# A change to a kernel

A Trainium2 kernel in Tile for eight cores. Each change is traced through the code before it is run; then its result is given, and at the end why.

## The inputs

From the reference program:

~~~python
D_MODEL = 1024
BATCH = 1
SEQ = 256
DEPTH = 2
POOL_WINDOWS = (2, 4, 8, 16)
POOL_GROUP_DIM = D_MODEL // 8
POOL_WIDTH = POOL_GROUP_DIM * len(POOL_WINDOWS)
ATTN_HEADS = 8
ATTN_HEAD_DIM = 64
ATTN_WIDTH = ATTN_HEADS * ATTN_HEAD_DIM
DILATED_BRANCHES = ((128, 1), (512, 4), (2048, 16))
ATTN_BLOCK = 128
EVEN_IN_WIDTH = POOL_WIDTH + 3 * ATTN_WIDTH
MIX_WIDTH = POOL_WIDTH + ATTN_WIDTH
SSM_EXPAND = 2
SSM_INNER = SSM_EXPAND * D_MODEL
SSM_HEAD_DIM = 64
SSM_HEADS = SSM_INNER // SSM_HEAD_DIM
SSM_GROUPS = 8
SSM_STATE = 128
SSM_CONV = 4
SSM_CHUNK = 128
SSM_CONV_DIM = SSM_INNER + 2 * SSM_GROUPS * SSM_STATE
SSM_IN_WIDTH = SSM_INNER + SSM_CONV_DIM + SSM_HEADS
PEER_HEADS = 8
PEER_N_KEYS = 128
PEER_N_EXPERTS = PEER_N_KEYS * PEER_N_KEYS
PEER_KEY_DIM = 256
PEER_HALF = PEER_KEY_DIM // 2
PEER_TOPK = 16
PEER_TOKEN_BLOCK = 128
PEER_V_SCALE = PEER_HEADS ** -0.5
N_EVEN = (DEPTH + 1) // 2
N_ODD = DEPTH // 2
EPS = 1e-6
~~~

The reference program's inputs, by name, type and shape, before any split over the cores:

~~~text
x: bfloat16 [1, 256, 1024]
attn_norm: bfloat16 [2, 1024]
ffn_norm: bfloat16 [2, 1024]
even_w_in: bfloat16 [1, 1024, 2048]
pool_w: bfloat16 [1, 4, 128, 128]
pool_scale: bfloat16 [1, 512]
q_gain: bfloat16 [1, 64]
k_gain: bfloat16 [1, 64]
even_w_out: bfloat16 [1, 1024, 1024]
ssm_w_in: bfloat16 [1, 1024, 6176]
conv_w: bfloat16 [1, 4, 4096]
conv_b: bfloat16 [1, 4096]
dt_bias: bfloat16 [1, 32]
a_log: bfloat16 [1, 32]
d_skip: bfloat16 [1, 32]
gate_gain: bfloat16 [1, 2048]
ssm_w_out: bfloat16 [1, 2048, 1024]
peer_w_q: bfloat16 [2, 1024, 2048]
peer_sub_keys: bfloat16 [2, 2, 128, 128]
peer_u: bfloat16 [2, 16384, 1024]
peer_v: bfloat16 [2, 16384, 1024]
~~~

## The kernel

This version passes the check below. Parts that the changes do not touch are left out, as marked.

~~~python
import numpy as np
import ml_dtypes
from concourse import mybir
import concourse.bass as bass
AX = ("core_a", "core_b", "hbm")
BF = mybir.dt.bfloat16
FH = mybir.dt.float16
F32 = mybir.dt.float32
I32 = mybir.dt.int32
OP = mybir.AluOpType
ACT = mybir.ActivationFunctionType
ALL = [list(range(8))]
EPS = 1e-6
ENGS = {mybir.EngineType.PE, mybir.EngineType.Activation, mybir.EngineType.DVE, mybir.EngineType.Pool, mybir.EngineType.SP}
DBG = None
def input_shard_spec():
    return {
        "pool_w": (None, ("core_a", "core_b"), "hbm", None),
        "pool_scale": (None, ("core_a", "core_b")),
        "dt_bias": (None, AX),
        "a_log": (None, AX),
        "d_skip": (None, AX),
# ... lines 23 to 67 left out
def kernel(tc, ins, outs):
    nc = tc.nc
    V, A, P, T, SP = nc.vector, nc.scalar, nc.gpsimd, nc.tensor, nc.sync
# ... lines 71 to 75 left out
    with ExitStack() as es:
# ... lines 77 to 80 left out
        def acc(shape=(128, 512), dt=F32):
            return psA.tile(list(shape), dt, name="acc", tag="acc")
        def mmt(shape=(128, 512), dt=F32):
            return psB.tile(list(shape), dt, name="mmt", tag="mmt")
# ... lines 85 to 88 left out
        rA = [pr.tile([128, 1024], FH, name=f"rA{i}") for i in range(4)]
        rH = [[pr.tile([128, 8, 128], FH, name=f"rH{i}{a}") for a in range(2)] for i in range(3)]
        rO = [pr.tile([128, 1024], BF, name=f"rO{i}") for i in range(2)]
        rI = [pr.tile([128, 48], FH, name=f"rI{i}") for i in range(4)]
        rG = [pr.tile([128, 8, 256], FH, name=f"rG{i}") for i in range(2)]
        shared = rA + rH[0] + rH[1] + rH[2] + rO + rI + rG
        cc = es.enter_context(tc.collective(replica_groups=ALL, shared_outs=[t[:] for t in shared], sems=40))
        semi = iter(cc.sems)
        trig = {}
        SYNC = mybir.DependencyInfo(mybir.DependencyClass.Sync, mybir.DependencyReason.DATA)
        def xfer(name, dst, src, **kw):
            s = next(semi)
            inc = cc.remote_dma_broadcast_einops(dst, src, remote_sem=s, **kw)
            trig[name] = cc.last_trigger
            cc.wait_inc(s, inc, acquire=[dst])
        def gate(dma, name):
            if name:
                t = trig[name] if isinstance(name, str) else name
                tc.add_manual_dep(dma.ins, getattr(t, "ins", t).name, SYNC, reason="dma turn")
        es.enter_context(tc.manual_schedule(engines=ENGS))
        def phase(name):
            cm = tc.sbuf_pool(name=name, bufs=1, reuse_waits="tile")
            return cm, cm.__enter__()
        m0cm, m0 = phase("m0")
        g3 = pw.tile([128, 3, 8], BF, name="g3")
        gA0 = m0.tile([128, 8], BF, name="gA0")
        ct = pw.tile([128, 384 + 768 + 256], mybir.dt.uint16, name="ct")
        idt = pw.tile([128, 128], mybir.dt.uint16, name="idt")
        xt = [m0.tile([128, 1024], BF, name=f"xt{a}") for a in range(2)]
# ... lines 118 to 122 left out
        w0 = m0.tile([128, 8, 4, 64], BF, name="w0")
# ... lines 124 to 127 left out
        vrB = pw.tile([32, 128], BF, name="vrB")
# ... lines 129 to 142 left out
        ht = m0.tile([128, 1152], mybir.dt.uint16, name="ht")
# ... lines 144 to 146 left out
        pwt = m0.tile([64, 128], BF, name="pwt")
        SP.dma_start(out=pwt[:], in_=ins["pool_w"][0, 0])
        wo_g = m0.tile([128, 1024], BF, name="wo_g")
        SP.dma_start(out=wo_g[:], in_=ins["even_w_out"][0, bass.ds((pid // 2) * 128, 128), :])
        wo_h = m0.tile([128, 1024], BF, name="wo_h")
        SP.dma_start(out=wo_h[64:128, :], in_=ins["even_w_out"][0, bass.ds(pid * 64 + 512, 64), :])
        xo = m0.tile([32, 1024], BF, name="xo")
        for a in range(2):
            SP.dma_start(out=xo[a * 16:(a + 1) * 16, :], in_=ins["x"][0, bass.ds(pid * 16 + a * 128, 16), :])
        u_tiles = {}
        u_next = {0: 0, 1: 0}
        u_pe = set()
        UT = {}
        VV = {}
        lands = {}
        def load_u(layer, j0, n, g, land=None, dve=True):
            t = None
            if land is not None:
                t = lands.get((layer, land))
                if t is None:
                    t = lands[layer, land] = puv.tile([128, 4, 1024], BF, name=f"v{land}", tag=f"v{land}")
            off = (j0 - 6) % 4
            for i in range(0, n, 2):
                if land is None:
                    t = pu.tile([128, 2, 1024], BF, name="un", tag="un")
                o = off + i if land is not None else 0
                gi = g[i // 2] if isinstance(g, list) else g
                if dve:
                    src = ins["peer_u"][layer, (j0 + i) * 128:(j0 + i + 2) * 128].rearrange("(e p) (b c) -> b p e c", p=32, b=4)
                    for b in range(4):
                        gate(SP.dma_start(out=t[32 * b:32 * b + 32, o:o + 2].rearrange("p j (e c) -> p (j e) c", e=4), in_=src[b]), gi)
                else:
                    src = ins["peer_u"][layer].rearrange("(j p) d -> p j d", p=128)
                    gate(SP.dma_start(out=t[:, o:o + 2], in_=src[:, j0 + i:j0 + i + 2]), gi)
                for q in range(2):
                    u_tiles[layer, j0 + i + q] = (t, o + q)
        def load_v(layer, q, g):
            src = ins["peer_v"][layer].rearrange("(j p) d -> p j d", p=128)
            v_ = puv.tile([128, 4, 1024], BF, name=f"v{q}", tag=f"v{q}")
            gate(SP.dma_start(out=v_[:], in_=src[:, 4 * q:4 * q + 4]), g)
            VV[layer, q] = v_
        pend = []
        def fill_pe(layer, n):
            for _ in range(n):
                j = u_next[layer]
                if j >= 16:
                    return
                u_next[layer] += 1
                if j % 4 == 0:
                    UT[layer, j // 4] = puv.tile([128, 4, 8, 128], BF, name=f"ut{j // 4}", tag=f"ut{j // 4}")
                pt = psT.tile([128, 8, 128], BF, name="pt", tag="pt")
                un, uj = u_tiles[layer, j]
                uv = un[:, uj].rearrange("e (p k) -> e k p", k=8)
                for k in range(8):
                    T.transpose(pt[:, k], uv[:, k], identb)
                u_pe.add((layer, j))
                pend.append((UT[layer, j // 4][:, j % 4], pt))
        def fill_dve(layer, n):
            for _ in range(n):
                j = u_next[layer]
                u_next[layer] += 1
                if j % 4 == 0:
                    UT[layer, j // 4] = puv.tile([128, 4, 8, 128], BF, name=f"ut{j // 4}", tag=f"ut{j // 4}")
                un, uj = u_tiles[layer, j]
                src = un[:, uj].bitcast(F32).rearrange("p (e i q) -> p q e i", e=4, q=4)
                V.transpose(UT[layer, j // 4][:, j % 4].rearrange("p k e -> p (k e)").bitcast(F32).rearrange("p (q e i) -> p q e i", q=4, e=4), src)
        def ut(layer, j, k):
            t = UT[layer, j // 4][:, j % 4]
            if (layer, j) in u_pe:
                return t[:, k]
            return t.rearrange("p k e -> p (k e)").rearrange("p (q e h) -> p q h e", q=4, h=2)[:, k // 2, k % 2]
        def fill_ev(eng):
            for e in eng:
                if not pend:
                    return
                dst, pt = pend.pop(0)
                if e == "A":
                    A.copy(dst, pt[:])
                else:
                    V.tensor_copy(dst, pt[:])
        def fill(layer, n, eng="AV"):
            for i in range(n):
                fill_pe(layer, 1)
                fill_ev(eng[i % len(eng)])
        wqs = [pw.tile([128, 8, 256], BF, name="wq0", tag="wq")]
        kr = pw.tile([128, 4, 128], BF, name="kr")
        SP.dma_start(out=wqs[0][:], in_=ins["peer_w_q"][0].rearrange("(p k) e -> p k e", k=8))
        SP.dma_start(out=kr[:], in_=ins["peer_sub_keys"].rearrange("l i k e -> k (l i) e"))
        load_u(0, 0, 6, "", dve=False)
        vr2 = pw.tile([32, 128], BF, name="vr2")
        V.memset(vr2[:], 0.0)
        wx = pw.tile([128, 8, 512], BF, name="wx")
        wz = pw.tile([128, 8, 260], BF, name="wz")
        wso = pw.tile([128, 2, 1024], BF, name="wso")
        hp = pw.tile([128, 3, 4], BF, name="hp")
        wsrc = ins["ssm_w_in"][0].rearrange("(p k) e -> p k e", k=8)
        def load_ssm_small():
            for i, nm in enumerate(("dt_bias", "a_log", "d_skip")):
                SP.dma_start(out=hp[:, i], in_=ins[nm][:, :].to_broadcast([128, 4]))
            for s in range(4):
                off = pid * 256 + s * 128 if s < 2 else pid * 128 + (2048 if s == 2 else 3072)
                SP.dma_start(out=vr2[4 * s:4 * s + 4, :], in_=ins["conv_w"][0, :, bass.ds(off, 128)])
                SP.dma_start(out=vr2[16 + s:17 + s, :], in_=ins["conv_b"][:, bass.ds(off, 128)])
            SP.dma_start(out=vr2[20:22, :], in_=ins["gate_gain"].rearrange("o (k p) -> (o k) p", p=128))
        def load_ssm_in(i, g):
            if i == 0:
                gate(SP.dma_start(out=wz[:, :, 256:260], in_=wsrc[:, :, bass.ds(pid * 4 + 6144, 4)]), g)
                gate(SP.dma_start(out=wx[:, :, 256:384], in_=wsrc[:, :, bass.ds(pid * 128 + 4096, 128)]), g)
            elif i == 1:
                gate(SP.dma_start(out=wx[:, :, 384:512], in_=wsrc[:, :, bass.ds(pid * 128 + 5120, 128)]), g)
            elif i == 2:
                gate(SP.dma_start(out=wx[:, :, 0:256], in_=wsrc[:, :, bass.ds(pid * 256 + 2048, 256)]), g)
            else:
                gate(SP.dma_start(out=wz[:, :, 0:256], in_=wsrc[:, :, bass.ds(pid * 256, 256)]), g)
        def load_wso(g):
            gate(SP.dma_start(out=wso[:], in_=ins["ssm_w_out"][0].rearrange("(c p) d -> p c d", p=128)), g)
        def load_wq1(g):
            wqs.append(pw.tile([128, 8, 256], BF, name="wq1", tag="wq"))
            gate(SP.dma_start(out=wqs[1][:], in_=ins["peer_w_q"][1].rearrange("(p k) e -> p k e", k=8)), g)
        wz0 = m0.tile([128, 512], BF, name="wz0")
        V.memset(wz0[:], 0.0)
        def warm(n, late=False):
            wps = acc()
            for _ in range(n):
                T.matmul(wps[:], ones16 if late else wz0[:, 0:128], c16[:, 0:4].rearrange("p c f -> p (c f)") if late else wz0[:], start=True, stop=True)
        warm(7)
        epsc = pw.tile([128, 1], F32, name="epsc")
        V.memset(epsc[:], EPS)
        ssq = m0.tile([128, 2], F32, name="ssq")
        junk = m0.tile([128, 1024], BF, name="junk")
        xg = m0.tile([128, 2, 8, 128], FH, name="xg")
        rx = m0.tile([128, 2], F32, name="rx")
        kk = m0.tile([128, 2, 64], F32, name="kk")
        lnx = m0.tile([128, 2], F32, name="lnx")
        gAf = m0.tile([128, 8], F32, name="gAf")
# ... lines 282 to 297 left out
        av = m0.tile([128, 2, 2, 64], FH, name="av")
        qkn = m0.tile([128, 2, 2, 64], FH, name="qkn")
        sq2 = m0.tile([128, 4], F32, name="sq2")
        lq = m0.tile([128, 4], F32, name="lq")
        rq = m0.tile([128, 4], F32, name="rq")
        rqx = m0.tile([128, 4], F32, name="rqx")
        junk2 = m0.tile([128, 64], BF, name="junk2")
        junk3 = m0.tile([128, 64], BF, name="junk3")
        vt = pw.tile([128, 32], F32, name="vt")
        gq = pw.tile([64, 1], F32, name="gq")
# ... lines 308 to 320 left out
        pwT = m0.tile([128, 64], FH, name="pwT")
        wcat = m0.tile([128, 1024], FH, name="wcat")
        P.tensor_copy(wcat[64:128, :], wo_h[64:128, :])
        qT = m0.tile([64, 256], FH, name="qT")
        kT = m0.tile([64, 256], FH, name="kT")
# ... lines 326 to 338 left out
        warm(2)
        T.matmul(wps2[0][:], pwT[:], wo_g[:, 0:512], start=True, stop=True)
        A.copy(wcat[0:64, 0:512], wps2[0][:])
        for a in range(2):
            V.tensor_tensor(qkn[:, a], prj[a][:, 1:3], rqx[:, 2 * a:2 * a + 2].unsqueeze(2).to_broadcast([128, 2, 64]), op=OP.mult)
            for i in range(2):
                T.transpose(pqk[:, i, a * 128:(a + 1) * 128], qkn[:, a, i], ident)
        T.matmul(wps2[1][:], pwT[:], wo_g[:, 512:1024], start=True, stop=True)
        V.tensor_scalar_mul(qT[:], pqk[:, 0], gq[:, 0:1])
        A.copy(kT[:], pqk[:, 1])
# ... lines 349 to 351 left out
        sc = [acc((128, 128)), acc((128, 256))]
        T.matmul(sc[0][:], qT[:, 0:128], kT[:, 0:128], start=True, stop=True)
        T.matmul(sc[1][:], qT[:, 128:256], kT[:], start=True, stop=True)
        catp = acc((128, 256))
        T.matmul(catp[0:64, :], av[:, 0, 0], pm[:, 0:256], start=True, stop=False)
        T.matmul(catp[0:64, 128:256], av[:, 1, 0], pm[:, 256:384], start=False, stop=True)
        warm(2)
        sb = [m0.tile([128, 128], F32, name="sb0"), m0.tile([128, 256], F32, name="sb1")]
        mx = m0.tile([128, 2], F32, name="mx")
        nmx = m0.tile([128, 2], F32, name="nmx")
        pr_t = [m0.tile([128, 128], FH, name="pr0"), m0.tile([128, 256], FH, name="pr1")]
        lsum = m0.tile([128, 2], F32, name="lsum")
        rl = m0.tile([128, 2], F32, name="rl")
        dg = m0.tile([128, 2, 128], FH, name="dg")
        pTp = [acc((128, 128)), acc((128, 256))]
        pT = [m0.tile([128, 128], FH, name="pT0"), m0.tile([128, 256], FH, name="pT1")]
        catT = [m0.tile([128, 128], FH, name=f"catT{a}") for a in range(2)]
        def soft_max(a):
            V.tensor_reduce(mx[:, a:a + 1], sb[a][:], axis=mybir.AxisListType.X, op=OP.max)
            V.tensor_scalar_mul(nmx[:, a:a + 1], mx[:, a:a + 1], -1.0)
            A.activation(pr_t[a][:], sb[a][:], ACT.Exp, bias=nmx[:, a:a + 1], accum_out=lsum[:, a:a + 1])
        def soft_norm(a):
            V.reciprocal(rl[:, a:a + 1], lsum[:, a:a + 1])
            V.tensor_scalar_mul(dg[:, a], ident, rl[:, a:a + 1])
            for b in range(a + 1):
                T.matmul(pTp[a][:, b * 128:(b + 1) * 128], pr_t[a][:, b * 128:(b + 1) * 128], dg[:, a], start=True, stop=True)
            A.copy(pT[a][:], pTp[a][:])
        def soft_out(a):
            for b in range(a + 1):
                T.matmul(catp[64:128, a * 128:(a + 1) * 128], av[:, b, 1], pT[a][:, b * 128:(b + 1) * 128], start=(b == 0), stop=(b == a))
            V.tensor_copy(catT[a][:], catp[:, a * 128:(a + 1) * 128])
        kTs = pw.tile([128, 4, 128], BF, name="kTs")
# ... lines 384 to 397 left out
        A.activation(pr_t[1][:], sb[1][:], ACT.Exp, bias=nmx[:, 1:2], accum_out=lsum[:, 1:2])
        T.matmul(pTp[0][:], pr_t[0][:], dg[:, 0], start=True, stop=True)
        A.copy(pT[0][:], pTp[0][:])
        warm(1)
        V.reciprocal(rl[:, 1:2], lsum[:, 1:2])
        V.tensor_scalar_mul(dg[:, 1], ident, rl[:, 1:2])
        def cat(a):
            for b in range(a + 1):
                T.matmul(catp[64:128, a * 128:(a + 1) * 128], av[:, b, 1], pT[a][:, b * 128:(b + 1) * 128], start=(b == 0), stop=(b == a))
        cat(0)
        V.tensor_copy(catT[0][:], catp[:, 0:128])
        for b in range(2):
            T.matmul(pTp[1][:, b * 128:(b + 1) * 128], pr_t[1][:, b * 128:(b + 1) * 128], dg[:, 1], start=True, stop=True)
        A.copy(pT[1][:], pTp[1][:])
        A.copy(kTs[:], kps[:])
        def send_half(name, ps2, rcv):
            sn = pn.tile([128, 1024], FH, name="sn", tag="sn")
            V.tensor_copy(sn[:, 0:512], ps2[0][:])
            A.copy(sn[:, 512:1024], ps2[1][:])
            xfer(name, rcv[:], sn[:], rearrange="R (S i) f -> S (R i) f")
        gn = pw.tile([128, 3, 8], F32, name="gn")
        h = [pw.tile([128, 8, 16], F32, name=f"h{a}") for a in range(2)]
        fill_pe(0, 1)
        for a in range(2):
            ps2 = [acc(), acc()]
            for hf in range(2):
                mm_half = T.matmul(ps2[hf][:], catT[a][:], wcat[:, hf * 512:(hf + 1) * 512], start=True, stop=True)
            if a == 0:
                cat(1)
# ... lines 427 to 432 left out
            if a == 0:
                V.tensor_copy(catT[1][:], catp[:, 128:256])
        load_u(0, 6, 2, mm_half, land=0, dve=False)
        V.tensor_copy(gn[:], g3[:])
        for a in range(2):
            V.tensor_copy(h[a][:], hps[:, 0:256].rearrange("p (k t) -> p k t", k=8)[:, :, a * 16:(a + 1) * 16])
        fill_ev("A")
        m0cm.__exit__(None, None, None)
        pk_ = es.enter_context(tc.sbuf_pool(name="pk_", bufs=1, reuse_waits="tile"))
        def reduce_half(a, rcv):
            ps = mmt((128, 8, 16))
            rv = rcv[:].rearrange("t (p k) -> t k p", k=8)
            for k in range(8):
                T.matmul(ps[:, k], rv[:, k], sel, start=True, stop=True)
            V.tensor_tensor(h[a][:], ps[:], h[a][:], op=OP.add)
        def rsqrt_dve(*jobs):
            w = [[pn.tile([128, n], dt, name=f"{nm}{n}") for nm, dt in (("nv", F32), ("nyi", I32), ("ntt", F32))] for _, _, n, _ in jobs]
            for (v, yi, tt), (dst, ssum, n, scale) in zip(w, jobs):
                V.tensor_scalar(v[:], ssum, scale, EPS, op0=OP.mult, op1=OP.add)
            for v, yi, tt in w:
                V.tensor_scalar(yi[:], v[:].bitcast(I32), -0.5, float(0x5F3759DF), op0=OP.mult, op1=OP.add)
            for it in range(2):
                for v, yi, tt in w:
                    V.tensor_tensor(tt[:], yi[:].bitcast(F32), yi[:].bitcast(F32), op=OP.mult)
                for v, yi, tt in w:
                    V.scalar_tensor_tensor(tt[:], tt[:], -0.5, v[:], op0=OP.mult, op1=OP.mult)
                for (v, yi, tt), (dst, ssum, n, scale) in zip(w, jobs):
                    V.scalar_tensor_tensor(dst if it == 1 else yi[:].bitcast(F32), tt[:], 1.5, yi[:].bitcast(F32), op0=OP.add, op1=OP.mult)
        def rn_a(a, rcv, goff):
            reduce_half(a, rcv)
            sq = pn.tile([128, 8, 16], BF, name="sq")
            A.activation(sq[:], h[a][:], ACT.Square)
            g = gn[:, goff]
            hg = pn.tile([128, 8, 16], F32, name="hg")
            V.tensor_tensor(hg[:], h[a][:], g.unsqueeze(2).to_broadcast([128, 8, 16]), op=OP.mult)
            return sq, hg
        def rn_ss(st):
            sq, hg = st
            ps = mmt((128, 16))
            for k in range(8):
                T.matmul(ps[:], onesb, sq[:, k], start=(k == 0), stop=(k == 7))
            rr = pn.tile([128, 16], F32, name="rr")
            return rr, ps
        def rn_gather(name, hg, rr, dst):
            hn = pn.tile([128, 8, 16], FH, name="hn")
            trig["e" + name] = V.tensor_tensor(hn[:], hg[:], rr[:].unsqueeze(1).to_broadcast([128, 8, 16]), op=OP.mult)
            xfer(name, dst[:], hn[:].rearrange("p k t -> p (k t)"), repeat="R p f -> S p R f")
        def rn_b(name, st, dst, newton=False):
            rr, ps = rn_ss(st)
            if newton:
                rsqrt_dve((rr[:], ps[:], 16, 1.0 / 1024))
            else:
                lr = pn.tile([128, 16], F32, name="lr")
                A.activation(lr[:], ps[:], ACT.Ln, scale=1.0 / 1024, bias=epsc[:])
                A.activation(rr[:], lr[:], ACT.Exp, scale=-0.5)
            rn_gather(name, st[1], rr, dst)
        def evr(t):
            return t[:].rearrange("p r (k i) -> p k r i", k=8)
        act = {}
        def front_q(layer, a, eng="V"):
            ev = evr(rH[0 if layer == 0 else 2][a])
            qTs = pk_.tile([128, 2, 128], FH, name=f"qTs{a}", tag=f"qTs{a}")
            ps = mmt((128, 2, 8, 16))
            for hf in range(2):
                for k in range(8):
                    T.matmul(ps[:, hf], wqs[layer][:, k, hf * 128:(hf + 1) * 128], ev[:, k], start=(k == 0), stop=(k == 7))
            A.copy(qTs[:, 0], ps[:, 0].rearrange("p r i -> p (r i)"))
            (A.copy if eng == "A" else V.tensor_copy)(qTs[:, 1], ps[:, 1].rearrange("p r i -> p (r i)"))
            return qTs
        def front_s(layer, qTs):
            s_ps = acc((128, 2, 128))
            for hf in range(2):
                T.matmul(s_ps[:, hf], qTs[:, hf], kTs[:, layer * 2 + hf], start=True, stop=True)
            return s_ps
        def pt_tile(shape, dt, name):
            return pk_.tile(shape, dt, name=name, tag=name)
        def topk_g(sc_ps, sfx):
            tv = pt_tile([128, 2, 16], F32, "tv" + sfx)
            se = pt_tile([128, 2, 128], I32, "se" + sfx)
            V.scalar_tensor_tensor(se[:], sc_ps[:].bitcast(I32), -128,
                                   ioi.unsqueeze(1).to_broadcast([128, 2, 128]), op0=OP.bitwise_and, op1=OP.bitwise_or)
            yield
            for l in range(2):
                V.max(tv[:, l, 0:8], se[:, l].bitcast(F32))
            yield
            for l in range(2):
                V.match_replace(se[:, l].bitcast(F32), tv[:, l, 0:8], se[:, l].bitcast(F32), -3.0e38)
            yield
            for l in range(2):
                V.max(tv[:, l, 8:16], se[:, l].bitcast(F32))
            yield
            span = pt_tile([128, 2], F32, "span" + sfx)
            V.tensor_tensor(span[:], tv[:, :, 0], tv[:, :, 15], op=OP.subtract)
            dd = pt_tile([128, 2, 16], F32, "dd" + sfx)
            V.tensor_tensor(dd[:], tv[:], tv[:, :, 0:1].to_broadcast([128, 2, 16]), op=OP.subtract)
            yield
            inv = pt_tile([128, 1], F32, "inv" + sfx)
            V.tensor_tensor(inv[:], span[:, 0:1], span[:, 1:2], op=OP.min)
            ti = pt_tile([128, 2, 16], I32, "ti" + sfx)
            tvi = tv[:].bitcast(I32)
            V.tensor_scalar(ti[:, 0], tvi[:, 0], 127, 7, op0=OP.bitwise_and, op1=OP.logical_shift_left)
            yield
            V.tensor_scalar(inv[:], inv[:], 1e-25, 1.0 / 32768, op0=OP.max, op1=OP.mult)
            V.tensor_scalar(ti[:, 1], tvi[:, 1], 127, None, op0=OP.bitwise_and)
            yield
            scl = pt_tile([128, 1], F32, "scl" + sfx)
            V.reciprocal(scl[:], inv[:])
            yield
            qi = pt_tile([128, 2, 16], I32, "qi" + sfx)
            V.tensor_scalar(dd[:], dd[:], scl[:], -40960.0, op0=OP.mult, op1=OP.max)
            yield
            V.tensor_scalar(qi[:], dd[:], 65000.0, None, op0=OP.add)
            yield
            pk = pt_tile([128, 2, 16], I32, "pk" + sfx)
            V.scalar_tensor_tensor(pk[:], qi[:], 14, ti[:], op0=OP.logical_shift_left, op1=OP.bitwise_or)
            cd = pt_tile([128, 60], I32, "cd" + sfx)
            o = 0
            for (a0, na, b0, nb) in ((0, 1, 0, 16), (1, 15, 0, 1), (1, 3, 1, 7), (4, 4, 1, 2)):
# ... lines 551 to 553 left out
                o += na * nb
            yield "cand"
            bt = pt_tile([128, 16], F32, "bt" + sfx)
            cr = pt_tile([128, 60], F32, "cr" + sfx)
            V.max(bt[:, 0:8], cd[:].bitcast(F32))
            yield
            V.match_replace(cr[:], bt[:, 0:8], cd[:].bitcast(F32), 0.0)
            yield
            V.max(bt[:, 8:16], cr[:])
            yield
            bti = bt[:].bitcast(I32)
            ix = pt_tile([128, 3, 16], I32, "ix" + sfx)
            V.tensor_scalar(ix[:, 2], bti, 14, None, op0=OP.logical_shift_right)
            V.tensor_scalar(ix[:, 0], bti, 7, 127, op0=OP.logical_shift_right, op1=OP.bitwise_and)
            yield
            qs = pt_tile([128, 16], F32, "qs" + sfx)
            V.tensor_scalar(qs[:], ix[:, 2], -130000.0, 0.5, op0=OP.add, op1=OP.mult)
# ... lines 571 to 581 left out
            V.reciprocal(dn[:], dn[:])
            yield
            ee = pt_tile([128, 16], F32, "ee" + sfx)
            zz = pt_tile([128, 1], F32, "zz" + sfx)
            V.scalar_tensor_tensor(ee[:], th[:], 1.0, dn[:], op0=OP.add, op1=OP.mult, accum_out=zz[:])
            yield
            V.reciprocal(zz[:], zz[:])
            yield
            V.tensor_scalar_mul(sidx[:, 2], ee[:], zz[:])
            yield
        topk_out = {}
        def run(g, upto=None, n=None):
            for x in g:
                if x and x == upto:
                    return
                if n is not None:
                    n -= 1
                    if n <= 0:
                        return
        def send_idx(layer, a, sidx):
            ip = mmt((16, 3, 128), FH)
            for q in range(3):
                T.transpose(ip[:, q], topk_out[sidx][:, q], ident)
            si = pt_tile([16, 8, 3, 16], FH, f"si{a}")
            V.tensor_copy(si[:].rearrange("k s q i -> k q s i"), ip[:].rearrange("k q (s i) -> k q s i", s=8))
            xfer(f"idx{layer}{a}", rI[layer * 2 + a][:], si[:].rearrange("k s q i -> k s (q i)"), rearrange="R k S f -> S (R k) f")
        def act_group(layer, a, g):
            list(act_gen(layer, a, g))
        def act_gen(layer, a, g):
            if a not in act:
                act[a] = pk_.tile([128, 16, 128], FH, name=f"act{a}", tag=f"act{a}")
            ev = evr(rH[0 if layer == 0 else 2][a])
            ps = acc((128, 4, 128))
            for jj in range(4):
                if jj == 2:
                    yield
                for k in range(8):
                    T.matmul(ps[:, jj].rearrange("p (r i) -> p r i", r=8), ut(layer, 4 * g + jj, k),
                             ev[:, k], start=(k == 0), stop=(k == 7))
            A.activation(act[a][:, 4 * g:4 * g + 4], ps[:], ACT.Gelu)
            yield
        def onehots_g(layer, a, out):
            idx = rI[layer * 2 + a][:].rearrange("p (q g u) -> p q g u", q=3, u=2)
            oh1 = pk_.tile([128, 8, 128, 2], FH, name="oh1", tag="oh1")
            oh2 = pk_.tile([128, 8, 128, 2], FH, name="oh2", tag="oh2")
            gs = pk_.tile([128, 8, 16, 16], FH, name=f"gs{a}", tag=f"gs{a}")
            out += [oh1, oh2, gs]
            for gh in range(2):
                sl = slice(4 * gh, 4 * gh + 4)
                iob = io2.unsqueeze(1).to_broadcast([128, 4, 128, 2])
                def bc(q):
                    return idx[:, q, sl].unsqueeze(2).to_broadcast([128, 4, 128, 2])
                V.tensor_tensor(oh2[:, sl], iob, bc(1), op=OP.is_equal)
                yield
                V.tensor_tensor(oh1[:, sl], iob, bc(0), op=OP.is_equal)
                yield
                V.tensor_tensor(oh1[:, sl], oh1[:, sl], bc(2), op=OP.mult)
                yield "half"
        def onehots(layer, a):
            out = []
            list(onehots_g(layer, a, out))
            return out
        def gate_mm(ohs, q, eng):
            oh1, oh2, gs = ohs
            ps = mmt((128, 4, 128))
            for t in range(4):
                tt = q * 4 + t
                T.matmul(ps[:, t], oh2[:, tt // 2, :, tt % 2], oh1[:, tt // 2, :, tt % 2], start=True, stop=True)
            dst = gs[:, :, :, q * 4:q * 4 + 4].rearrange("p s j t -> p (s j) t")
            if eng == "A":
                A.copy(dst, ps[:].rearrange("p t e -> p e t"))
            else:
                V.tensor_copy(dst, ps[:].rearrange("p t e -> p e t"))
        def send_gates(layer, a, ohs):
            xfer(f"gate{layer}{a}", rG[a][:], ohs[2][:].rearrange("p s j t -> p s (j t)"), rearrange="R p S f -> S p R f")
        def apply_gates(a):
            gv = rG[a][:].rearrange("p r (j t) -> p j r t", j=16)
            for j0, n in ((12, 4), (0, 4), (4, 8)):
                av_ = act[a][:, j0:j0 + n].rearrange("p j (r t) -> p j r t", r=8)
                V.tensor_tensor(av_, av_, gv[:, j0:j0 + n], op=OP.mult)
        VORD = [12, 13, 14, 15, 0, 1, 2, 3, 4, 5, 6, 7, 8, 9, 10, 11]
        def experts(layer, a, hf, js, st):
            if hf not in st:
                st[hf] = acc()
            for j in [VORD[i] for i in js]:
                T.matmul(st[hf][:], act[a][:, j], VV[layer, j // 4][:, j % 4, hf * 512:(hf + 1) * 512],
                         start=(j == VORD[0]), stop=(j == VORD[15]))
        def send_experts(layer, a, hf, st):
            sn = pn.tile([128, 512], FH, name="snv", tag="snv")
            trig[f"e{layer}{a}{hf}"] = V.tensor_copy(sn[:, 0:256], st[hf][:, 0:256])
            A.copy(sn[:, 256:512], st[hf][:, 256:512])
            xfer(f"ffn{layer}{a}{hf}", rA[2 + a][:, hf * 512:(hf + 1) * 512], sn[:], rearrange="R (S i) f -> S (R i) f")
        r0 = rn_a(0, rA[0], 0)
        fill_ev("V")
        warm(2, True)
        fill_pe(0, 1)
        rr0, ps0 = rn_ss(r0)
        lr = pn.tile([128, 16], F32, name="lr")
        A.activation(lr[:], ps0[:], ACT.Ln, scale=1.0 / 1024, bias=epsc[:])
        A.activation(rr0[:], lr[:], ACT.Exp, scale=-0.5)
        r1 = rn_a(1, rA[1], 0)
        rn_gather("ag00", r0[1], rr0, rH[0][0])
        fill_pe(0, 1)
        fill_ev("V")
        warm(1, True)
        rn_b("ag01", r1, rH[0][1])
        warm(2, True)
        fill_pe(0, 1)
        fill_ev("VV")
        warm(1, True)
        load_u(0, 8, 2, "ag01", land=0, dve=False)
        load_u(0, 10, 4, "ag01", land=1)
        load_u(0, 14, 2, "ag01", land=2)
        load_v(0, 3, "ag01")
        A.preload_act_table_set("gelu_and_others")
        fill(0, 1, "V")
        q0 = front_q(0, 0, "A")
        s0 = front_s(0, q0)
        g0 = topk_g(s0, "a")
        run(g0, n=4)
        fill_pe(0, 1)
        q1 = front_q(0, 1, "A")
        fill_ev("A")
        ag = act_gen(0, 0, 0)
        next(ag)
        s1 = front_s(0, q1)
        g1 = topk_g(s1, "b")
        run(g0, "cand")
        fill(0, 1, "A")
        next(ag)
        run(g1, n=4)
        run(g0)
        act_group(0, 0, 1)
        run(g1, "cand")
        fill_pe(0, 2)
        send_idx(0, 0, "a")
        fill_ev("AA")
        act_group(0, 1, 0)
        fill_dve(0, 2)
        o0 = []
        og = onehots_g(0, 0, o0)
        for _ in range(6):
            run(og, n=1)
            run(g1, n=2)
        run(g1)
        act_group(0, 1, 1)
        load_v(0, 0, "idx00")
        load_v(0, 1, "idx00")
        act_group(0, 0, 2)
        gate_mm(o0, 0, "A")
        gate_mm(o0, 1, "A")
        send_idx(0, 1, "b")
        ag = act_gen(0, 1, 2)
        next(ag)
        gate_mm(o0, 2, "A")
        gate_mm(o0, 3, "A")
        send_gates(0, 0, o0)
        next(ag)
        fill_dve(0, 4)
        o1 = []
        og = onehots_g(0, 1, o1)
        run(og, "half")
        load_v(0, 2, "gate00")
        load_ssm_small()
        load_u(1, 0, 4, "gate00")
        act_group(0, 0, 3)
        act_group(0, 1, 3)
        A.preload_act_table_set("natural_log_exp_and_others")
        apply_gates(0)
        run(og)
        st = {}
        experts(0, 0, 0, range(2), st)
        gate_mm(o1, 0, "A")
        gate_mm(o1, 1, "A")
        experts(0, 0, 0, range(2, 6), st)
        gate_mm(o1, 2, "A")
        gate_mm(o1, 3, "A")
        send_gates(0, 1, o1)
        load_ssm_in(0, "gate01")
        experts(0, 0, 0, range(6, 16), st)
        apply_gates(1)
        send_experts(0, 0, 0, st)
        fill_dve(1, 4)
        load_ssm_in(1, "e000")
        experts(0, 0, 1, range(16), st)
        send_experts(0, 0, 1, st)
        load_ssm_in(2, "e001")
        vt2_ps = mmt((128, 32), BF)
        T.transpose(vt2_ps[:], vr2[:], identb[0:32, 0:32])
        vt2 = pw.tile([128, 32], F32, name="vt2")
        V.tensor_copy(vt2[:], vt2_ps[:])
        hpf = pw.tile([128, 3, 4], F32, name="hpf")
        V.tensor_copy(hpf[:], hp[:])
        dcol = pw.tile([128, 2], F32, name="dcol")
        for hh in range(4):
            V.tensor_scalar_mul(dcol[(hh % 2) * 64:(hh % 2) * 64 + 64, hh // 2:hh // 2 + 1], hpf[(hh % 2) * 64:(hh % 2) * 64 + 64, 2, hh:hh + 1], 0.5)
        an = pw.tile([128, 4], F32, name="an")
        A.activation(an[:], hpf[:, 1], ACT.Exp)
        id4 = pw.tile([4, 4], F32, name="id4")
        V.tensor_copy(id4[:], identb[0:4, 0:4])
        m1cm, m1 = phase("m1")
        cdiag = m1.tile([128, 20, 128], BF, name="cdiag")
        def make_cdiag(lo, hi):
            for i in range(lo, hi):
                P.tensor_scalar(cdiag[:, i], identb, vt2[:, i:i + 1], 1.0, op0=OP.mult, op1=OP.mult)
        make_cdiag(0, 10)
        xp = m1.tile([128, 4, 260], FH, name="xp")
        V.memset(xp[:, :, 0:3], 0.0)
        xc = m1.tile([128, 4, 256], FH, name="xc")
        st = {}
        experts(0, 1, 0, range(16), st)
        send_experts(0, 1, 0, st)
        make_cdiag(10, 20)
        r0 = rn_a(0, rA[2], 2)
        experts(0, 1, 1, range(4), st)
        rn_b("ag10", r0, rH[1][0])
        load_ssm_in(3, "eag10")
        experts(0, 1, 1, range(4, 16), st)
        send_experts(0, 1, 1, st)
        load_wso("e011")
        load_u(1, 4, 2, "e011")
        S = [{}, {}]
        def flat(ps):
            return ps[:].rearrange("p c r i -> p c (r i)")
        def silu2(name, src):
            e = m1.tile([128, 2, 128], F32, name=name, tag=name[:2])
            A.activation(e[:], src, ACT.Tanh, scale=0.5)
            return e
        def conv(a, c0):
            cv = mmt((128, 2, 128))
            o = a * 128
            for c in range(c0, c0 + 2):
                for j in range(4):
                    T.matmul(cv[:, c - c0], cdiag[:, c * 4 + j], xp[:, c, j + o:j + o + 128], start=(j == 0), stop=False)
                T.matmul(cv[:, c - c0], cdiag[:, 16 + c], ones16, start=False, stop=True)
            return cv
        def proj(a, w, c0):
            ev = evr(rH[1][a])
            ps = acc((128, 2, 8, 16))
            for c in range(2):
                for k in range(8):
                    T.matmul(ps[:, c], w[:, k, (c0 + c) * 128:(c0 + c + 1) * 128], ev[:, k], start=(k == 0), stop=(k == 7))
            return ps
        def ssm_bc(a):
            ev = evr(rH[1][a])
            o = a * 128
            s_ = S[a]
            dps = mmt((4, 8, 16))
            for k in range(8):
                T.matmul(dps[:], wz[:, k, 256:260], ev[:, k], start=(k == 0), stop=(k == 7))
            bc_ps = proj(a, wx, 2)
            dts = m1.tile([4, 128], F32, name=f"dts{a}")
            V.tensor_copy(dts[:], dps[:].rearrange("p r i -> p (r i)"))
            V.tensor_copy(xp[:, 2:4, 3 + o:131 + o], flat(bc_ps))
            dtp = mmt((128, 4))
            T.transpose(dtp[:], dts[:], id4[:])
            dtr = m1.tile([128, 4], F32, name=f"dtr{a}")
            V.tensor_tensor(dtr[:], dtp[:], hpf[:, 0], op=OP.add)
            ab = m1.tile([128, 4], F32, name=f"ab{a}")
            V.scalar_tensor_tensor(ab[:], dtr[:], -1.0, dtr[:], op0=OP.mult, op1=OP.max)
            A.activation(ab[:], ab[:], ACT.Exp, scale=-1.0)
            if a == 0:
                A.activation(ab[:], ab[:], ACT.Ln, bias=1.0)
            s_.update(dtr=dtr, ab=ab)
        def ssm_ln(a):
            u = S[a]["ab"]
            y = m1.tile([128, 4], F32, name=f"ly{a}")
            e = m1.tile([128, 4], F32, name=f"le{a}")
            S[a]["ab"] = y
            V.tensor_scalar(e[:], u[:], -0.30685, 1.0, op0=OP.mult, op1=OP.add)
            V.tensor_tensor(y[:], e[:], u[:], op=OP.mult)
            for _ in range(2):
                A.activation(e[:], y[:], ACT.Exp, scale=-1.0)
                yield
                V.scalar_tensor_tensor(e[:], u[:], 1.0, e[:], op0=OP.add, op1=OP.mult)
                V.scalar_tensor_tensor(y[:], e[:], -1.0, y[:], op0=OP.add, op1=OP.add)
            yield
        def ssm_dt(a):
            s_ = S[a]
            dt_t = m1.tile([128, 4], F32, name=f"dt_t{a}")
            V.scalar_tensor_tensor(dt_t[:], s_["dtr"][:], 0.0, s_["ab"][:], op0=OP.max, op1=OP.add)
            ndA = m1.tile([128, 4], FH, name=f"ndA{a}")
            V.tensor_tensor(ndA[:], dt_t[:], an[:], op=OP.mult)
            dA = m1.tile([128, 4], FH, name=f"dA{a}")
            V.tensor_scalar_mul(dA[:], ndA[:], -1.0)
            s_.update(dt=dt_t, dA=dA, ndA=ndA)
        def ssm_x(a):
            o = a * 128
            x_ps = proj(a, wx, 0)
            V.tensor_copy(xp[:, 0:2, 3 + o:131 + o], flat(x_ps))
        def ssm_z(a):
            S[a]["z"] = proj(a, wz, 0)
        def ssm_conv(a, c0):
            o = a * 128
            cv = conv(a, c0)
            sg = silu2(f"e{'x' if c0 == 0 else 'b'}{a}", cv[:])
            V.scalar_tensor_tensor(xc[:, c0:c0 + 2, o:o + 128], sg[:], 1.0, cv[:], op0=OP.add, op1=OP.mult)
        def ssm_dec(a):
            s_ = S[a]
            dec = m1.tile([128, 4, a + 1, 128], FH, name=f"dec{a}")
            for s in range(a, -1, -1):
                d_ps = acc((128, 4, 128))
                for hh in range(4):
                    b1 = s_["dA"][:, hh:hh + 1].to_broadcast([128, 128])
                    if s < a:
                        b0 = S[0]["dA"][:, hh:hh + 1].to_broadcast([128, 128])
                        T.matmul(d_ps[:, hh], b0, ones16, start=(hh == 0), stop=False)
                    T.matmul(d_ps[:, hh], b1, tri, start=(s == a and hh == 0), stop=False)
                T.matmul(d_ps[:], tri, S[s]["ndA"][:].unsqueeze(2).to_broadcast([128, 4, 128]), start=False, stop=(s < a))
                if s == a:
                    T.matmul(d_ps[:], identb, maskneg.unsqueeze(1).to_broadcast([128, 4, 128]), start=False, stop=True)
                A.activation(dec[:, :, s], d_ps[:], ACT.Exp)
            s_["dec"] = dec
        def ssm_zg(a):
            s_ = S[a]
            s_["zt"] = silu2(f"ez{a}", flat(s_["z"]))
        def ssm_zm(a):
            s_ = S[a]
            zg = s_["zg"] = s_["zt"]
            V.scalar_tensor_tensor(zg[:], zg[:], 1.0, flat(s_["z"]), op0=OP.add, op1=OP.mult)
        def ssm_mid(a):
            s_ = S[a]
            o = a * 128
            cb_ps = mmt((128, a + 1, 128))
            for s in range(a + 1):
                T.matmul(cb_ps[:, s], xc[:, 2, s * 128:(s + 1) * 128], xc[:, 3, o:o + 128], start=True, stop=True)
            xT_ps = mmt((128, 4, 64), FH)
            for c in range(2):
                T.transpose(xT_ps[:, 2 * c:2 * c + 2].rearrange("p h e -> p (h e)"), xc[:, c, o:o + 128], ident)
            dec = s_["dec"]
            cb = m1.tile([128, (a + 1) * 128], FH, name=f"cb{a}")
            V.tensor_scalar_mul(cb[:], cb_ps[:].rearrange("p s l -> p (s l)"), 0.25)
            xdt = m1.tile([128, 4, 64], FH, name=f"xdt{a}")
            V.scalar_tensor_tensor(xdt[:], xT_ps[:], 0.5, s_["dt"][:].unsqueeze(2).to_broadcast([128, 4, 64]), op0=OP.mult, op1=OP.mult)
            s_["xdt"] = xdt
            df = dec[:].rearrange("p h s l -> p h (s l)")
            V.tensor_tensor(df, df, cb[:].unsqueeze(1).to_broadcast([128, 4, (a + 1) * 128]), op=OP.mult)
        def ssm_y(a):
            s_ = S[a]
            y_ps = acc((128, 2, 128))
            for hh in range(4):
                yh = y_ps[(hh % 2) * 64:(hh % 2) * 64 + 64, hh // 2]
                for s in range(a + 1):
                    T.matmul(yh, S[s]["xdt"][:, hh], s_["dec"][:, hh, s], start=(s == 0), stop=(s == a))
            s_["y"] = y_ps
        def ssm_gate(a):
            s_ = S[a]
            o = a * 128
            y_ps = s_["y"]
            y1 = m1.tile([128, 2, 128], F32, name=f"y1{a}")
            ysq = m1.tile([128, 2, 128], BF, name=f"ysq{a}")
            for c in range(2):
                V.scalar_tensor_tensor(y1[:, c], xc[:, c, o:o + 128], dcol[:, c:c + 1], y_ps[:, c], op0=OP.mult, op1=OP.add)
            V.scalar_tensor_tensor(y1[:], y1[:], 0.5, s_["zg"][:], op0=OP.mult, op1=OP.mult)
            s_.update(y1=y1, ysq=ysq)
        def ssm_sq(a):
            s_ = S[a]
            A.activation(s_["ysq"][:], s_["y1"][:], ACT.Square)
        def ssm_yt(a):
            s_ = S[a]
            yT = s_["yT"] = m1.tile([128, 2, 128], FH, name=f"yT{a}")
            for c in range(2):
                V.tensor_scalar_mul(yT[:, c], s_["y1"][:, c], vt2[:, 20 + c:21 + c])
        def ssm_ss(a):
            s_ = S[a]
            ss_ps = mmt((128, 1))
            for c in range(2):
                T.matmul(ss_ps[:], s_["ysq"][:, c], onesb[:, 0:1], start=(c == 0), stop=(c == 1))
            ry = s_["ry"] = m1.tile([128, 1], F32, name=f"ry{a}")
            return ry[:], ss_ps[:], 1, 1.0 / 256
        def ssm_out(a):
            s_ = S[a]
            yT, ry = s_["yT"], s_["ry"]
            ps2 = [acc(), acc()]
            for hf in range(2):
                for c in range(2):
                    T.matmul(ps2[hf][:], yT[:, c], wso[:, c, hf * 512:(hf + 1) * 512], start=(c == 0), stop=(c == 1))
            s_["o"] = ps2
        def ssm_send(a):
            ry, ps2 = S[a]["ry"], S[a]["o"]
            sn = pn.tile([128, 1024], FH, name="sn", tag="sn")
            V.tensor_scalar_mul(sn[:, 0:512], ps2[0][:], ry[:])
            A.activation(sn[:, 512:1024], ps2[1][:], ACT.Copy, scale=ry[:])
            xfer(f"mix1{a}", rA[a][:], sn[:], rearrange="R (S i) f -> S (R i) f")
        ssm_bc(0)
        r1 = rn_a(1, rA[3], 2)
        ssm_dt(0)
        ssm_x(0)
        rn_b("ag11", r1, rH[1][1])
        A.preload_act_table_set("exp_and_others")
        load_u(1, 6, 2, "eag11")
        load_u(1, 8, 2, "eag11")
        load_wq1("eag11")
        ssm_z(0)
        ssm_conv(0, 2)
        ssm_conv(0, 0)
        ssm_dec(0)
        ssm_zg(0)
        fill_dve(1, 2)
        load_u(1, 10, 2, "ag11")
        ssm_bc(1)
        ln1 = ssm_ln(1)
        next(ln1)
        ssm_mid(0)
        ssm_x(1)
        next(ln1)
        ssm_y(0)
        ssm_zm(0)
        next(ln1)
        ssm_dt(1)
        ssm_gate(0)
        ssm_conv(1, 2)
        ssm_sq(0)
        ssm_yt(0)
        ssm_conv(1, 0)
        ssm_z(1)
        rsqrt_dve(ssm_ss(0))
        ssm_dec(1)
        ssm_zg(1)
        ssm_mid(1)
        ssm_out(0)
        ssm_send(0)
        fill_dve(1, 2)
        load_u(1, 12, 2, "mix10")
        A.preload_act_table_set("gelu_and_others")
        ssm_y(1)
        ssm_zm(1)
        ssm_gate(1)
        ssm_sq(1)
        r0 = rn_a(0, rA[0], 1)
        ssm_yt(1)
        rr0, rps = rn_ss(r0)
        rsqrt_dve((rr0[:], rps[:], 16, 1.0 / 1024), ssm_ss(1))
        rn_gather("ag20", r0[1], rr0, rH[2][0])
        load_u(1, 14, 2, "ag20")
        load_v(1, 3, "ag20")
        ssm_out(1)
        ssm_send(1)
        fill_dve(1, 4)
        m1cm.__exit__(None, None, None)
        act.clear()
        load_v(1, 0, "mix11")
        q0 = front_q(1, 0)
        s0 = front_s(1, q0)
        act_group(1, 0, 0)
        g0 = topk_g(s0, "a")
        run(g0, "cand")
        act_group(1, 0, 1)
        fill_dve(1, 4)
        r1 = rn_a(1, rA[1], 1)
        rn_b("ag21", r1, rH[2][1], newton=True)
        run(g0, "best")
        load_v(1, 1, "ag21")
        act_group(1, 0, 2)
        act_group(1, 0, 3)
        run(g0)
        q1 = front_q(1, 1, "A")
        s1 = front_s(1, q1)
        send_idx(1, 0, "a")
        load_v(1, 2, "idx10")
        act_group(1, 1, 0)
        g1 = topk_g(s1, "b")
        run(g1, n=4)
        o0 = onehots(1, 0)
        run(g1, "cand")
        act_group(1, 1, 1)
        gate_mm(o0, 0, "A")
        gate_mm(o0, 1, "A")
        run(g1, "best")
        ag = act_gen(1, 1, 2)
        next(ag)
        gate_mm(o0, 2, "A")
        gate_mm(o0, 3, "A")
        send_gates(1, 0, o0)
        next(ag)
        run(g1)
        act_group(1, 1, 3)
        apply_gates(0)
        st = {}
        experts(1, 0, 0, range(2), st)
        send_idx(1, 1, "b")
        o1 = onehots(1, 1)
        experts(1, 0, 0, range(2, 16), st)
        gate_mm(o1, 0, "A")
        gate_mm(o1, 1, "A")
        experts(1, 0, 1, range(2), st)
        gate_mm(o1, 2, "A")
        gate_mm(o1, 3, "A")
        send_gates(1, 1, o1)
        send_experts(1, 0, 0, st)
        experts(1, 0, 1, range(2, 16), st)
        apply_gates(1)
        send_experts(1, 0, 1, st)
        def final_begin(a):
            hi = pn.tile([128, 8, 16], BF, name="hhi")
            V.tensor_copy(hi[:], h[a][:])
            lo = pn.tile([128, 8, 16], BF, name="hlo")
            V.tensor_tensor(lo[:], h[a][:], hi[:], op=OP.subtract)
            return hi, lo
        def final_sum(a, hf, hl):
            ps = acc((16, 512))
            pv = ps[:].rearrange("t (p k) -> t k p", k=8)
            for k in range(8):
                T.matmul(pv[:, k], hl[0][:, k], identb[:, 64 * hf:64 * hf + 64], start=(k == 0), stop=False)
                T.matmul(pv[:, k], hl[1][:, k], identb[:, 64 * hf:64 * hf + 64], start=False, stop=False)
            T.matmul(ps[:], sel, rA[2 + a][:, hf * 512:(hf + 1) * 512], start=False, stop=True)
            return ps
        def final_send(a, ps2):
            ob = pn.tile([16, 1024], BF, name="ob")
            V.tensor_copy(ob[:, 0:512], ps2[0][:])
            A.copy(ob[:, 512:1024], ps2[1][:])
            xfer(f"out{a}", rO[a][:], ob[:], repeat="R p f -> S (R p) f")
            SP.dma_start(out=out[0, a * 128:(a + 1) * 128], in_=rO[a][:])
        hl = [final_begin(0), final_begin(1)]
        st = {}
        experts(1, 1, 0, range(16), st)
        send_experts(1, 1, 0, st)
        experts(1, 1, 1, range(16), st)
        send_experts(1, 1, 1, st)
        final_send(0, [final_sum(0, 0, hl[0]), final_sum(0, 1, hl[0])])
        final_send(1, [final_sum(1, 0, hl[1]), final_sum(1, 1, hl[1])])
~~~

## The check

Each version is built for the chip and then run in the instruction-level simulator with its race detector on. The run must end, and the outputs must be finite and agree with the reference within bounds. A version can fail by a data race, a semaphore race, a deadlock, NaN or inf, wrong values, a read of memory that it has not written, or a refusal by the build. The simulator fills memory that was never written with NaN and refuses most reads of bytes that still belong to an earlier tile. Tile gives a tile its slot at its first write; tiles of one tag take their slots in the order in which the code first writes them, while other ready work may be reordered; a deadlock over slots is found when the kernel is built.

## Change 1, to the kernel above

~~~diff
--- before.py
+++ after.py
@@ -165,7 +165,7 @@
                 t = lands.get((layer, land))
                 if t is None:
                     t = lands[layer, land] = puv.tile([128, 4, 1024], BF, name=f"v{land}", tag=f"v{land}")
-            off = (j0 - 6) % 4
+            off = (j0 - 6) % 4 if layer == 0 else j0 % 4
             for i in range(0, n, 2):
                 if land is None:
                     t = pu.tile([128, 2, 1024], BF, name="un", tag="un")
@@ -445,19 +445,26 @@
             for k in range(8):
                 T.matmul(ps[:, k], rv[:, k], sel, start=True, stop=True)
             V.tensor_tensor(h[a][:], ps[:], h[a][:], op=OP.add)
-        def rsqrt_dve(*jobs):
+        def rsqrt_g(*jobs):
             w = [[pn.tile([128, n], dt, name=f"{nm}{n}") for nm, dt in (("nv", F32), ("nyi", I32), ("ntt", F32))] for _, _, n, _ in jobs]
             for (v, yi, tt), (dst, ssum, n, scale) in zip(w, jobs):
                 V.tensor_scalar(v[:], ssum, scale, EPS, op0=OP.mult, op1=OP.add)
+            yield
             for v, yi, tt in w:
                 V.tensor_scalar(yi[:], v[:].bitcast(I32), -0.5, float(0x5F3759DF), op0=OP.mult, op1=OP.add)
+            yield
             for it in range(2):
                 for v, yi, tt in w:
                     V.tensor_tensor(tt[:], yi[:].bitcast(F32), yi[:].bitcast(F32), op=OP.mult)
+                yield
                 for v, yi, tt in w:
                     V.scalar_tensor_tensor(tt[:], tt[:], -0.5, v[:], op0=OP.mult, op1=OP.mult)
+                yield
                 for (v, yi, tt), (dst, ssum, n, scale) in zip(w, jobs):
                     V.scalar_tensor_tensor(dst if it == 1 else yi[:].bitcast(F32), tt[:], 1.5, yi[:].bitcast(F32), op0=OP.add, op1=OP.mult)
+                yield
+        def rsqrt_dve(*jobs):
+            list(rsqrt_g(*jobs))
         def rn_a(a, rcv, goff):
             reduce_half(a, rcv)
             sq = pn.tile([128, 8, 16], BF, name="sq")
@@ -689,8 +696,8 @@
         fill_pe(0, 1)
         fill_ev("VV")
         warm(1, True)
-        load_u(0, 8, 2, "ag01", land=0, dve=False)
-        load_u(0, 10, 4, "ag01", land=1)
+        load_u(0, 8, 2, "ag01", dve=False)
+        load_u(0, 10, 4, "ag01")
         load_u(0, 14, 2, "ag01", land=2)
         load_v(0, 3, "ag01")
         A.preload_act_table_set("gelu_and_others")
@@ -766,6 +773,7 @@
         experts(0, 0, 1, range(16), st)
         send_experts(0, 0, 1, st)
         load_ssm_in(2, "e001")
+        load_u(1, 4, 2, "e001")
         vt2_ps = mmt((128, 32), BF)
         T.transpose(vt2_ps[:], vr2[:], identb[0:32, 0:32])
         vt2 = pw.tile([128, 32], F32, name="vt2")
@@ -798,8 +806,8 @@
         load_ssm_in(3, "eag10")
         experts(0, 1, 1, range(4, 16), st)
         send_experts(0, 1, 1, st)
+        fill_dve(1, 2)
         load_wso("e011")
-        load_u(1, 4, 2, "e011")
         S = [{}, {}]
         def flat(ps):
             return ps[:].rearrange("p c r i -> p c (r i)")
@@ -979,6 +987,7 @@
         ssm_zg(0)
         fill_dve(1, 2)
         load_u(1, 10, 2, "ag11")
+        load_u(1, 12, 4, "ag11", land=3)
         ssm_bc(1)
         ln1 = ssm_ln(1)
         next(ln1)
@@ -1001,8 +1010,6 @@
         ssm_mid(1)
         ssm_out(0)
         ssm_send(0)
-        fill_dve(1, 2)
-        load_u(1, 12, 2, "mix10")
         A.preload_act_table_set("gelu_and_others")
         ssm_y(1)
         ssm_zm(1)
@@ -1013,64 +1020,74 @@
         rr0, rps = rn_ss(r0)
         rsqrt_dve((rr0[:], rps[:], 16, 1.0 / 1024), ssm_ss(1))
         rn_gather("ag20", r0[1], rr0, rH[2][0])
-        load_u(1, 14, 2, "ag20")
-        load_v(1, 3, "ag20")
+        load_v(1, 0, "ag20")
+        fill_dve(1, 2)
         ssm_out(1)
         ssm_send(1)
         fill_dve(1, 4)
         m1cm.__exit__(None, None, None)
         act.clear()
-        load_v(1, 0, "mix11")
+        load_v(1, 1, "mix11")
         q0 = front_q(1, 0)
         s0 = front_s(1, q0)
+        g0 = topk_g(s0, "a")
         act_group(1, 0, 0)
-        g0 = topk_g(s0, "a")
-        run(g0, "cand")
-        act_group(1, 0, 1)
-        fill_dve(1, 4)
+        run(g0, n=4)
         r1 = rn_a(1, rA[1], 1)
-        rn_b("ag21", r1, rH[2][1], newton=True)
-        run(g0, "best")
-        load_v(1, 1, "ag21")
+        ag = act_gen(1, 0, 1)
+        next(ag)
+        run(g0, n=3)
+        rr1, rps = rn_ss(r1)
+        next(ag)
+        for _ in rsqrt_g((rr1[:], rps[:], 16, 1.0 / 1024)):
+            run(g0, n=1)
+        rn_gather("ag21", r1[1], rr1, rH[2][1])
+        load_v(1, 2, "ag21")
+        run(g0)
         act_group(1, 0, 2)
-        act_group(1, 0, 3)
-        run(g0)
+        fill_dve(1, 2)
         q1 = front_q(1, 1, "A")
+        send_idx(1, 0, "a")
+        load_v(1, 3, "idx10")
+        ag = act_gen(1, 0, 3)
+        next(ag)
         s1 = front_s(1, q1)
-        send_idx(1, 0, "a")
-        load_v(1, 2, "idx10")
-        act_group(1, 1, 0)
+        next(ag)
         g1 = topk_g(s1, "b")
         run(g1, n=4)
-        o0 = onehots(1, 0)
-        run(g1, "cand")
-        act_group(1, 1, 1)
+        o0 = []
+        og = onehots_g(1, 0, o0)
+        for _ in range(6):
+            run(og, n=1)
+            run(g1, n=2)
+        run(g1)
+        act_group(1, 1, 0)
         gate_mm(o0, 0, "A")
         gate_mm(o0, 1, "A")
-        run(g1, "best")
-        ag = act_gen(1, 1, 2)
-        next(ag)
+        act_group(1, 1, 1)
         gate_mm(o0, 2, "A")
         gate_mm(o0, 3, "A")
         send_gates(1, 0, o0)
-        next(ag)
-        run(g1)
+        send_idx(1, 1, "b")
+        o1 = []
+        og = onehots_g(1, 1, o1)
+        run(og, "half")
+        act_group(1, 1, 2)
         act_group(1, 1, 3)
         apply_gates(0)
         st = {}
+        run(og)
         experts(1, 0, 0, range(2), st)
-        send_idx(1, 1, "b")
-        o1 = onehots(1, 1)
-        experts(1, 0, 0, range(2, 16), st)
         gate_mm(o1, 0, "A")
         gate_mm(o1, 1, "A")
-        experts(1, 0, 1, range(2), st)
+        experts(1, 0, 0, range(2, 6), st)
         gate_mm(o1, 2, "A")
         gate_mm(o1, 3, "A")
         send_gates(1, 1, o1)
+        experts(1, 0, 0, range(6, 16), st)
+        apply_gates(1)
         send_experts(1, 0, 0, st)
-        experts(1, 0, 1, range(2, 16), st)
-        apply_gates(1)
+        experts(1, 0, 1, range(16), st)
         send_experts(1, 0, 1, st)
         def final_begin(a):
             hi = pn.tile([128, 8, 16], BF, name="hhi")
~~~

### Trace

1. The hunks in order.
- `off`: for layer 1 the column inside a landing tile becomes `j0 % 4`.
- `rsqrt_dve` becomes generator `rsqrt_g` with a draining wrapper. Tile names `nv`, `nyi`, `ntt` are kept.
- Layer 0 rows 8-13 move from tags `v0`/`v1` to three `un` tiles.
- `load_u(1,4,2)` moves earlier, gated by `e001`, and a `fill_dve(1,2)` is added after the last layer-0 send.
- `load_u(1,12,4,"ag11",land=3)` replaces two `un` loads. One `fill_dve(1,2)` after `ssm_send(0)` goes, and one appears after the `ag20` gather.
- `load_v(1,0..3)` get gates `ag20`, `mix11`, `ag21`, `idx10`.
- The layer-1 PEER section is reordered: topk steps, act groups, one-hots, gates, experts.

2. Do the landing columns fit? For `(1,12,4,land=3)`, `off = 12 % 4 = 0`. At i=0, `o=0`, filling columns 0-1; at i=2, `o=2`, filling columns 2-3 of `[128,4,1024]`. The old formula would give `(12-6)%4 = 2` and then column 4, so the new branch is needed. For layer 0, `(0,6,land=0)` gives 0 and `(0,14,land=2)` gives 8%4=0. With `land is None`, `o=0` on a two-column tile. `u_tiles` records `(t, o+q)`, the same columns that were written.

3. Is any half of a landing tile now read unwritten? `lands[0,0]` holds only rows 6 and 7, in columns 0-1. Rows 8 and 9 are looked up through `u_tiles` and now point at an `un` tile. `lands[0,2]` is still read only for 14 and 15. Closed.

4. Do PE and DVE layouts still match the loads? The printed layer-0 fills are PE 1, 1, 1, 1, then 1, 1, 1, 2, then DVE 2 and 4: fifteen. Sixteen are needed, so one fill lies in an omitted line before the `r0` section. With it, rows 0-4 are done before the loads of row 8, then 5, 6, 7, then 8-9 by PE, 10-11 and 12-15 by DVE. `load_u(0,8,2,"ag01",dve=False)` is for PE and `load_u(0,10,4,"ag01")` has the DVE layout. They agree.

5. Layer-1 fills: `fill_dve(1,4)` does 0-3, the new one 4-5, after `ssm_zg(0)` 6-7, after `ag20` 8-9, after `ssm_send(1)` 10-13, after `act_group(1,0,2)` 14-15. The total is sixteen. The loads for each pair stand earlier in the code: 4 at `e001`, 6 and 8 at `eag11`, 10 and 12-15 at `ag11`. The consumers: group 0 needs 0-3, group 1 needs 4-7, group 2 needs 8-11 and is issued after 13, group 3 is issued after 15. No KeyError and no unwritten `UT` column.

6. Can the `un` rotation deadlock? The buffer count is omitted, so several are tried. The sequence is n0-n2 = layer 0 rows 0,2,4; n3=8, n4=10, n5=12; n6..n11 = layer 1 rows 0,2,4,6,8,10.
- With three slots, n3 and n4 need rows 0-3, already transposed. n5 needs rows 4-5; row 5 is in `fill(0,1,"V")`, which depends on no later SP load. n6 needs 8-9 and n7 needs 10-11, both filled earlier in program order. n8 needs 12-13, done by `fill_dve(0,4)`. n9 and n10 need layer 1 rows 0-3. n11 needs rows 4-5, done by the new fill before it.
- With two slots, n5 needs rows 8-9, whose PE work depends on n3, not on SP loads behind n5. n8 needs rows 0-1, n10 needs 4-5, n11 needs 6-7; `fill_dve(1,2)` directly precedes it.
More slots only relax this. No cycle appears.

7. Tags `v0` to `v3`. `v3`: layer 0 `VV[0,3]` is last read by `experts(0,1,1,range(4))`, well before `land=3` writes. Its landed rows are last read by the fill of 14-15, which precedes `load_v(1,3,"idx10")`; the expert matmuls beginning at `VORD` 12 come later. `v0`: `load_v(1,0,"ag20")` follows all layer-0 experts. `v1` loses its landing tile, so `load_v(0,1)` is simply its first owner. `v2` needs rows 14-15, filled before `gate00`. Order across engines comes from Tile's release dependencies, not from queue position.

8. Are the gate names defined at use? `e001` is set by `send_experts(0,0,1)`, `ag11` by `rn_b`, `ag20` and `ag21` by `rn_gather`, `mix11` by `ssm_send(1)`, `idx10` by `send_idx(1,0)`. Each stands before its use. Any SP stall is on a trigger with no printed dependency on an SP load behind it.

9. `rsqrt_g` yields 2 + 2·3 = 8 times, and the write of `dst` comes before the eighth. The `for` exhausts it before `rn_gather` reads `rr1`. Each trip advances `g0` by one; 4+3+8=15 steps, then `run(g0)` finishes it. `list(...)` keeps the old callers complete. Could `run(g0)` stop early? With `upto=None` the test `x and x == upto` is false, so `"cand"` does not stop it, and `topk_out["a"]` is complete before `send_idx(1,0,"a")`. The omitted topk lines are unchanged.

10. PSUM. `act_gen(1,0,1)` is suspended with its `acc` tile open while `rn_ss` uses `mmt`, another pool. `s0` is released by the first topk step, issued before the next `acc`. `act_gen(1,0,3)` is open while `front_s` takes a second `acc`; is a second slot available? Layer 0 does exactly this with `act_gen(0,0,0)`, and `pTp` and `sc` hold pairs, so two live `acc` tiles fit. The Trainium skill's PSUM page warns that a second start flag in a bank clears bits; live tiles do not share a bank, so the suspended group is untouched. Within `act_gen` each `jj` finishes its k loop before the yield.

11. One-hots. `onehots_g` yields six times; the loop takes all six, so `o0` is complete before `gate_mm`. `oh1`/`oh2` have one slot: `onehots_g(1,1)` is traced after `gate_mm(o0,3)`, which releases it, and PE reaches those matmuls without DVE's later work. `run(og,"half")` stops after three steps; the bare `run(og)` ends the rest before `gate_mm(o1,0)`.

12. Could the new cross-core order hang? `gate10` is now sent before `idx11`. `gate10` needs `idx10`, PE matmuls and ScalarE copies. `idx11` needs `run(g1)`, done before. DVE then waits for `idx11`, later for `gate10`, both sent beforehand on every core in the same order. `apply_gates(1)` waits on `gate11`, whose matmuls precede it and need only `act[0]`. `send_experts(1,0,0)` follows; nothing in `gate11` depends on it.

13. Receive buffers: `rG[0]` and `rG[1]` are rewritten only by cores that already took `ag20`/`ag21` data from all cores, later than the layer-0 `apply_gates`. `rI[2]`, `rI[3]` and `rH[2]` have one writer round. `rA[2+a]` was consumed by `rn_a(a, rA[2+a], 2)` before `ag1x`. Each xfer takes its own `next(semi)` and their number is unchanged.

14. `act[0]` is multiplied by `apply_gates(0)` after all four groups, and `act[1]` likewise, before its experts. `hl` needs only `h`, final after `ag21`. No tile grows and no new tag appears.

15. No fault was found. The riskiest access is the landing of rows 12-15 in tag `v3` followed by `load_v(1,3,"idx10")`; the `fill_dve(1,2)` after `act_group(1,0,2)` closes it by reading the last rows first. What remains open is the omitted pool depth. The forecast is a pass.

Verdict before the run: it passes the check (chance of passing: 88 in 100).

### Result

The version passed the check.

## Why change 1 passed

A near version read memory that it had not written, or went out of bounds:

~~~text
concourse.bass_interp.WorkerFailure: Worker process crashed during simulation: 1 (exit code 1), 2 (exit code 1), 3 (exit code 1), 4 (exit code 1), 5 (exit code 1), 7 (exit code 1), 8 (exit code 1)
Worker 1 raised RuntimeError: Attempt to read data for sbuf tensor ut3_2043 (id: 275) accessed memory that's potentially conflicting with
- ut3_1032 (line 209, id: 157)
(The other workers' errors are in this exception's `raised`, and on stderr.)
~~~

From that version to this one:

~~~diff
--- before.py
+++ after.py
@@ -986,4 +986,5 @@
         ssm_dec(0)
         ssm_zg(0)
+        fill_dve(1, 2)
         load_u(1, 10, 2, "ag11")
         load_u(1, 12, 4, "ag11", land=3)
~~~

The riskiest point is the layer-1 transpose count. Each fill advances `u_next[1]`, so adding or dropping one shifts the rows of every later one. This version issues `fill_dve(1, 4)`, then 2, 2, 2, 4 and 2, which is 16, and the last, after `act_group(1, 0, 2)`, writes rows 14 and 15. `act_gen(1, 0, 3)` follows and reads rows 12 to 15 through `ut(layer, 4 * g + jj, k)`, all in `UT[1, 3]`.

The line that keeps this right is `fill_dve(1, 2)` after `ssm_zg(0)`. The near version lacks it, and its fills come to 4+2+2+4+2 = 14. Its last fill writes rows 12 and 13, so columns 2 and 3 of the layer-1 `ut3` tile have no writer.

The message shows a read of `ut3_2043` meeting bytes of `ut3_1032`, which share tag `ut3`. The code makes one such tile per layer, so these are the layer-1 and layer-0 tiles. The message does not name the reader; the first read of an unwritten column in the code is the `jj` 2 matmul of `act_gen(1, 0, 3)`.

The rule comes from the message and the stated check: bytes not written in the new tile still belong to the earlier one. Allocating the tile at row 12 does not fill its other columns. Loading rows 14 and 15 into `v3` does not either.

On a chip. No chip run of this version is shown, and a pass in the simulator leaves that open.

The trace in hindsight. The forecast was right. Step 5 decided it, by counting sixteen filled rows and placing group 3 after row 15.

Step 7, "filled before `gate00`", is false: `fill_dve(0, 4)` follows `send_gates(0, 0, o0)`. Step 10, "issued before the next `acc`", is false: `act_group(1, 0, 0)` precedes `run(g0, n=4)`, so two `acc` tiles are live. Step 12, "is now sent before", names no change: `gate10` already preceded `idx11`; the move puts `idx11` before `apply_gates(0)`. Step 12, "need only `act[0]`", is false: `gate_mm` reads `oh1` and `oh2`.

Steps 4 and 9 rested partly on left-out lines, and step 6 tried guessed depths. The pass settles the pool-depth doubt for the build and simulator.

To carry over. When fills that advance a shared row counter are moved or removed, re-add the total and check that every row of each tile is written before the group that reads it.
